# A change to a kernel

A Trainium2 kernel in Tile for eight cores. Each change is traced through the code before it is run; then its result is given, and at the end why.

## The inputs

From the reference program:

~~~python
D_MODEL = 2048
BATCH = 1
SEQ = 512
DEPTH = 2
N_EVEN = (DEPTH + 1) // 2
N_ODD = DEPTH // 2
RMS_EPS = 1e-6
DA_HEADS = 8
DA_QK_DIM = 64
DA_V_DIM = 2 * DA_QK_DIM
DA_WIDTH = DA_HEADS * DA_V_DIM
DA_QK_WIDTH = DA_HEADS * 2 * DA_QK_DIM
DA_QBLOCK = 128
GD_HEADS = 8
GD_DK = 128
GD_DV = 128
GD_WIDTH = GD_HEADS * GD_DV
GD_QKV = 2 * GD_HEADS * GD_DK + GD_WIDTH
GD_CONV = 4
GD_CHUNK = 64
EVEN_MIX = DA_WIDTH + GD_WIDTH
EV_A_END = 2 * DA_QK_WIDTH + 2 * DA_WIDTH
EV_SPLITS = (DA_QK_WIDTH, 2 * DA_QK_WIDTH, 2 * DA_QK_WIDTH + DA_WIDTH, EV_A_END, EV_A_END + GD_QKV, EV_A_END + GD_QKV + GD_WIDTH, EV_A_END + GD_QKV + GD_WIDTH + GD_HEADS)
EVEN_IN = EV_A_END + GD_QKV + GD_WIDTH + 2 * GD_HEADS
SW_HEADS = 32
SW_KV_HEADS = 4
SW_GROUP = SW_HEADS // SW_KV_HEADS
SW_HEAD_DIM = 64
SW_WIDTH = SW_HEADS * SW_HEAD_DIM
SW_KV_WIDTH = SW_KV_HEADS * SW_HEAD_DIM
SW_WINDOW = 128
ODD_SPLITS = (SW_WIDTH, SW_WIDTH + SW_KV_WIDTH, SW_WIDTH + 2 * SW_KV_WIDTH)
def setup_float32(seed: int = 0) -> dict:
    key = jax.random.key(0)
    ks = jax.random.split(key, 21)
    f32 = jnp.float32
    d = D_MODEL
    def nrm(k, shape, s):
        return jax.random.normal(k, shape, f32) * s
    dt = jnp.exp(jax.random.uniform(ks[14], (N_EVEN, GD_HEADS), f32, math.log(1e-3), math.log(1e-1)))
    return {
        'x': nrm(ks[0], (BATCH, SEQ, d), 1.0),
        'c': nrm(ks[1], (BATCH, d), 1.0),
        'norm_w': 1.0 + nrm(ks[2], (DEPTH, d), 0.02),
        'ada_w': nrm(ks[3], (DEPTH, d, 3 * d), 0.5 * d ** -0.5),
        'ada_b': nrm(ks[4], (DEPTH, 3 * d), 0.02),
        'ev_w_in': nrm(ks[5], (N_EVEN, d, EVEN_IN), d ** -0.5),
        'ev_w_out': nrm(ks[6], (N_EVEN, EVEN_MIX, d), EVEN_MIX ** -0.5),
        'ev_lam_q1': nrm(ks[7], (N_EVEN, DA_QK_DIM), 0.1),
        'ev_lam_k1': nrm(ks[8], (N_EVEN, DA_QK_DIM), 0.1),
        'ev_lam_q2': nrm(ks[9], (N_EVEN, DA_QK_DIM), 0.1),
        'ev_lam_k2': nrm(ks[10], (N_EVEN, DA_QK_DIM), 0.1),
        'ev_diff_norm': 1.0 + nrm(ks[11], (N_EVEN, DA_V_DIM), 0.02),
        'ev_conv_w': nrm(ks[12], (N_EVEN, GD_CONV, GD_QKV), GD_CONV ** -0.5),
        'ev_A_log': jnp.log(jax.random.uniform(ks[13], (N_EVEN, GD_HEADS), f32, 1.0, 16.0)),
        'ev_dt_bias': dt + jnp.log(-jnp.expm1(-dt)),
        'ev_delta_norm': 1.0 + nrm(ks[15], (N_EVEN, GD_DV), 0.02),
        'od_w_in': nrm(ks[16], (N_ODD, d, ODD_IN), d ** -0.5),
        'od_w_out': nrm(ks[17], (N_ODD, SW_WIDTH, d), SW_WIDTH ** -0.5),
        'od_sinks': nrm(ks[18], (N_ODD, SW_HEADS), 0.5),
        'final_norm_w': 1.0 + nrm(ks[19], (d,), 0.02),
    }
def setup_float32(seed=0):
    import zlib
    import numpy as np
    out = dict(_drawn_inputs(seed))
    spreads = {}
    factors = {'norm_w': 8.0,
     'ada_b': 3.316,
     'ev_lam_q1': 64.0,
     'ev_lam_k1': 64.0,
     'ev_lam_q2': 8.0,
     'ev_lam_k2': 8.0,
     'ev_diff_norm': 8.0,
     'ev_A_log': 3.03,
     'ev_delta_norm': 8.0,
     'od_sinks': 64.0,
     'final_norm_w': 8.382}
    for name, (base, spread) in spreads.items():
        noise = np.random.default_rng([zlib.crc32(name.encode()), seed]).standard_normal(out[name].shape)
        drawn = base * np.exp(spread * noise) if base else spread * noise
        out[name] = jnp.asarray(drawn.astype(out[name].dtype))
    for name, factor in factors.items():
        out[name] = (out[name] * factor).astype(out[name].dtype)
    return out
def setup_inputs():
    return {k: jnp.asarray(v).astype(jnp.bfloat16) for k, v in setup_float32(0).items()}
~~~

## The kernel

This version passes the check below. Parts that the changes do not touch are left out, as marked.

~~~python
import numpy as np
import ml_dtypes
import concourse.bass as bass
import concourse.tile as tile
from concourse import mybir
BF = mybir.dt.bfloat16
F = mybir.dt.float32
U16 = mybir.dt.uint16
H = mybir.dt.float16
ACT = mybir.ActivationFunctionType
ALU = mybir.AluOpType
AX = mybir.AxisListType.X
GROUPS = [list(range(8))]
EPS = 1e-6
D = 2048
T = 512
KT = 16
NB = 4
def input_shard_spec():
    eight = ("core_a", "core_b", "hbm")
    return {
        "c": (None, eight),
        "ada_w": (None, eight, None),
        "ev_w_out": (None, None, eight),
        "od_w_out": (None, None, eight),
    }
# ... lines 27 to 31 left out
        same = (i[:, None] // (2 * b)) == (i[None, :] // (2 * b))
# ... lines 33 to 73 left out
def kernel(tc: tile.TileContext, ins: dict, outs: list) -> None:
    nc = tc.nc
    out = outs[0]
    V, S, G, PE, SP = nc.vector, nc.scalar, nc.gpsimd, nc.tensor, nc.sync
# ... lines 78 to 86 left out
        def __init__(self, e):
            self.e = e
        def __getattr__(self, name):
            f = getattr(self.e, name)
            if not callable(f):
                return f
            def call(*a, **k):
                r = f(*a, **k)
                if pinned[0] and hasattr(r, "ins"):
                    tc.keep_in_program_order(r)
                return r
            return call
    V, S, G, PE = Eng(V), Eng(S), Eng(G), Eng(PE)
# ... lines 100 to 102 left out
    with contextlib.ExitStack() as es:
# ... lines 104 to 110 left out
        pacc = es.enter_context(tc.psum_pool(name="pacc", bufs=2))
# ... lines 112 to 114 left out
        def ct(shape, dt, name):
            return cst.tile(shape, dt, name=name)
        ph_ = {}
        def wt(shape, dt, name, tag=None):
            return ph_["wk"].tile(shape, dt, name=name, tag=tag or name)
        class _Rot:
            def tile(self, shape, dt, name, tag):
                return ph_["rot"].tile(shape, dt, name=name, tag=tag)
        rot = _Rot()
        def open_phase(name):
            if "es" in ph_:
                ph_["es"].close()
            e = contextlib.ExitStack()
            ph_["wk"] = e.enter_context(tc.tile_pool(name="wk" + name, bufs=1, reuse_waits="tile"))
            ph_["rot"] = e.enter_context(tc.tile_pool(name="rot" + name, bufs=2, reuse_waits="tile"))
            ph_["es"] = e
        def mt(shape, dt, name):
            return mid.tile(shape, dt, name=name)
        def acc(shape=(128, 512), dt=F):
            return pacc.tile(list(shape), dt, name="acc", tag="acc")
        def trp(shape, dt=H):
            return ptr.tile(list(shape), dt, name="trp", tag="trp")
        def dp(shape, dt=F):
            return pd.tile(list(shape), dt, name="dp", tag="dp")
        def lt(shape, dt, name, tag=None):
            return late.tile(shape, dt, name=name, tag=tag or name)
        def gp(shape, dt=F):
            return pg.tile(list(shape), dt, name="gp", tag="gp")
        cT = ct([128, 2], BF, "cT")
        SP.dma_start(out=cT[:], in_=ins["c"][0, :].rearrange("(k p) -> p k", p=128))
        adaw = ins["ada_w"]
        def load_ada(layer, part):
            t = ap_.tile([128, 2, D], BF, name="ada", tag="ada")
            SP.dma_start(out=t[:], in_=adaw[layer, :, part * D:(part + 1) * D].rearrange("(k p) c -> p k c", p=128))
            return t
        pack = ct([128, pack_np.shape[1]], BF, "pack")
        ident = pack[:, 0:128]
        SP.dma_start(out=pack[:, 0:128], in_=pack_d[:, 0:128])
        rows = ct([128, 128], BF, "rows")
        S.dma_start(out=rows[0:32, :], in_=ins["norm_w"][:, :].rearrange("l (k p) -> (l k) p", p=128))
        S.dma_start(out=rows[32:128, :], in_=ins["ada_b"][:, :].rearrange("l (k p) -> (l k) p", p=128))
# ... lines 156 to 159 left out
        S.dma_start(out=fpack[:], in_=fpack_d[:, :])
        xt = []
        for tb in range(NB):
            t = big.tile([128, D], BF, name=f"x{tb}", tag=f"C{tb}")
# ... lines 164 to 168 left out
        def wcol(src, base, width, tilecols, mult=None):
            mult = width if mult is None else mult
            SP.dma_start(
                out=tilecols,
                in_=src[0, :, bass.ds(pid * mult + base, width)].rearrange("(k p) c -> p k c", p=128),
            )
        evw = ins["ev_w_in"]
        odw = ins["od_w_in"]
        w_bq = wp.tile([128, KT, 128], BF, name="w_bq", tag="w4")
        w_bkv = wp.tile([128, 2, KT, 128], BF, name="w_bkv", tag="w8b")
        w_bk, w_bv = w_bkv[:, 0], w_bkv[:, 1]
        w_aqk = wp.tile([128, 2, KT, 128], BF, name="w_aqk", tag="w8")
        w_aq, w_ak = w_aqk[:, 0], w_aqk[:, 1]
        w_nat = wp.tile([128, KT, 384], BF, name="w_nat", tag="w12")
# ... lines 183 to 213 left out
        def late_loads():
            r = [load_ada(0, 2), load_ada(1, 0)]
            w_eo = wp.tile([128, KT, 256], BF, name="w_eo", tag="w_eo")
            SP.dma_start(out=w_eo[:], in_=ins["ev_w_out"][0, :, :].rearrange("(k p) c -> p k c", p=128))
            r += [load_ada(1, 1), load_ada(1, 2)]
            SP.dma_start(out=xown[:], in_=ins["x"][0, :, bass.ds(pid * 256, 256)].rearrange("(t p) c -> p t c", p=128))
            SP.dma_start(out=swc[:], in_=sw_d[bass.ds(pid, 1), :, :, :].rearrange("o a b c -> (o a) b c"))
            SP.dma_start(out=swk[:], in_=swk_d[:, :])
            SP.dma_start(out=sinka[:], in_=sink_d[bass.ds(pid, 1), :, :].rearrange("o p h -> (o p) h"))
            SP.dma_start(out=fw[:], in_=ins["final_norm_w"][bass.ds(pid * 256, 256)].rearrange("(o c) -> o c", o=1).partition_broadcast(128))
            return r, w_eo
        def layer1_loads():
            w_okk = wp.tile([128, KT, 128], BF, name="w_okk", tag="w4")
            w_ov = wp.tile([128, KT, 64], BF, name="w_ov")
            w_oq = wp.tile([128, KT, 256], BF, name="w_oq", tag="w8b")
            w_oz = wp.tile([128, KT, 256], BF, name="w_oz", tag="w8")
            half = pid >> 1
            for i_ in range(2):
                SP.dma_start(out=w_okk[:, :, i_ * 64:(i_ + 1) * 64], in_=odw[0, :, bass.ds(half * 64 + 2048, 64)].rearrange("(k p) c -> p k c", p=128))
            SP.dma_start(out=w_ov[:], in_=odw[0, :, bass.ds(half * 64 + 2304, 64)].rearrange("(k p) c -> p k c", p=128))
            wcol(odw, 0, 256, w_oq[:])
            wcol(odw, 2560, 256, w_oz[:])
            return w_okk, w_ov, w_oq, w_oz
# ... lines 237 to 241 left out
        G.memset(ones_b[:], 1.0)
        def rsqrt(dst, src, scale, shape):
            n = shape[1]
            G.tensor_scalar(dst, src, scale, EPS, op0=ALU.mult, op1=ALU.add)
            G.tensor_tensor(dst, dst, nh[:, 0:n], op=ALU.pow)
# ... lines 247 to 254 left out
        identh = ct([128, 128], H, "identh")
# ... lines 256 to 263 left out
        def gemv(dst_ps, col0, ada):
            for j in range(KT):
                for k in range(2):
                    PE.matmul(dst_ps[:, col0 + j, :], lhsT=ada[:, k, j * 128:(j + 1) * 128], rhs=cond[:, k, :], start=(k == 0), stop=(k == 1))
        def exchange(dst, src, nbytes_pat="R p f -> S p R f"):
            with tc.collective(replica_groups=GROUPS, shared_outs=[dst], sems=1) as cc:
                inc = cc.remote_dma_broadcast_einops(dst, src, remote_sem=cc.sems[0], repeat=nbytes_pat)
                cc.wait_inc(cc.sems[0], inc, acquire=[dst])
# ... lines 272 to 286 left out
        hTt = [big.tile([128, 4, T], H, name=f"hT{i}", tag=f"B{i}") for i in range(4)]
# ... lines 288 to 292 left out
        for tb in range(NB):
            jk = big.tile([128, D], BF, name=f"junk{tb}", tag=f"A{tb}")
# ... lines 295 to 310 left out
        hLt = [big.tile([128, 4, T], H, name=f"hL{i}", tag=f"A{i}") for i in range(4)]
# ... lines 312 to 314 left out
        hf_t = [ap_.tile([128, 4, T], F, name=f"hfa{i}", tag="ada") for i in range(2)]
        hf_t.append(wp.tile([128, 4, T], F, name="hfw", tag="w_eo"))
        hf_all = [hf_t[i // 4][:, i % 4, :] for i in range(12)]
        hf_all += [late.tile([128, T], F, name=f"hfl{i}", tag=t)[:] for i, t in enumerate(("kTa", "qTa", "rhs", "dnz"))]
        def low_part(k):
            dst = hL[k]
            if k % 8 in (2, 5, 7):
                G.tensor_scalar(hf_all[k], hf_all[k], sh0[:, k:k + 1], None, op0=ALU.add)
                G.tensor_tensor(dst, hf_all[k], hT[k], op=ALU.subtract)
            else:
                V.scalar_tensor_tensor(dst, hf_all[k], sh0[:, k:k + 1], hT[k], op0=ALU.add, op1=ALU.subtract)
# ... lines 326 to 339 left out
        def projT(w):
            a = acc()
            for i_, h in enumerate((hT, hL)):
                for k in range(KT):
                    PE.matmul(a[:], lhsT=w[:, k, :], rhs=h[k], start=(i_ == 0 and k == 0), stop=(i_ == 1 and k == KT - 1))
            return a
        cacc = {1: acc(), 0: acc(), 2: gp([128, T])}
        for k in range(KT):
            for s, w in ((1, w_bk), (0, w_bq), (2, w_bv)):
                PE.matmul(cacc[s][:], lhsT=w[:, k, :], rhs=hT[k], start=(k == 0), stop=(k == KT - 1))
        baps = gp([128, NB, 16])
        for k in range(KT):
            for tb in range(NB):
# ... lines 353 to 362 left out
        def conv_branch(s):
            a = cacc[s]
            S.activation(xp[:, s, 3:515], a[:], ACT.Copy)
            cps = gp([128, T])
            for j in range(4):
                PE.matmul(cps[:], lhsT=dg[:, s * 4 + j, :], rhs=xp[:, s, j:j + T], start=(j == 0), stop=(j == 3))
            th = rot.tile([128, T], F, name="cth_", tag="t2")
            S.activation(th[:], cps[:], ACT.Tanh, scale=8.0)
            V.scalar_tensor_tensor(gT[:, s, :], th[:], 1.0, cps[:], op0=ALU.add, op1=ALU.mult)
            if s < 2:
                S.activation(sq[:, s, :], gT[:, s, :], ACT.Square)
        conv_branch(1)
        conv_branch(0)
        conv_branch(2)
        ssps = gp([128, 2, 4])
        for s in range(2):
            for n in range(NB):
# ... lines 380 to 400 left out
        bet = ct([128, 4], F, "bet")
        S.activation(bet[:], ba[:, :, 0], ACT.Tanh, scale=0.5)
        sj = ct([128, 4], F, "sj")
        V.tensor_scalar(bet[:], bet[:], 1.0, 32.0, op0=ALU.add, op1=ALU.mult)
# ... lines 405 to 412 left out
        V.scalar_tensor_tensor(yab[:], ya[:], -1.0, ya[:], op0=ALU.mult, op1=ALU.max)
        S.activation(ey[:, 0:4], yab[:], ACT.Exp, scale=-1.0)
        eal = ct([128, 1], F, "eal")
        S.activation(eal[:], smf[:, 0:1], ACT.Exp)
# ... lines 417 to 421 left out
        V.tensor_scalar(gg[:], gg[:], eal[:, 0:1], -1.0, op0=ALU.mult, op1=ALU.mult)
        gcps = gp([128, 2, 4])
        PE.matmul(gcps[:, 0, :], lhsT=upf, rhs=gg[:], start=True, stop=True)
        PE.matmul(gcps[:, 1, :], lhsT=onesf, rhs=gg[:], start=True, stop=True)
# ... lines 426 to 442 left out
        V.tensor_scalar(ngc[:], gc[:, 0, :], -1.0, None, op0=ALU.mult)
        rowps = gp([128, NB, 128])
        PE.matmul(rowps[:].rearrange("p a b -> p (a b)"), lhsT=onesf, rhs=gup[:].rearrange("p a b -> p (a b)"), start=True, stop=True)
        PE.matmul(rowps[:], lhsT=ident, rhs=imask.unsqueeze(1).to_broadcast([128, NB, 128]), start=False, stop=True, skip_group_check=True)
# ... lines 447 to 450 left out
        for s in range(3):
            tp = trp([128, NB, 128])
            for n in range(NB):
                PE.transpose(tp[:, n, :], gT[:, s, n * 128:(n + 1) * 128], identh[:])
            t = (lt if s == 0 else wt)([128, NB, 128], H, f"nat{s}")
            if s == 0:
                S.activation(t[:], tp[:], ACT.Copy)
            else:
                V.tensor_copy(t[:], tp[:])
            nat.append(t)
        qn, kn, vn = nat
        rhs = lt([128, NB, 2, 128], H, "rhs")
        kd = lt([128, NB, 128], H, "kd")
        for n in range(NB):
            V.tensor_scalar(rhs[:, n, 0, :], vn[:, n, :], irk[:, n:n + 1], None, op0=ALU.mult)
            V.tensor_scalar(rhs[:, n, 1, :], kn[:, n, :], eg[:, n:n + 1], None, op0=ALU.mult)
            V.tensor_scalar(kd[:, n, :], kn[:, n, :], edec[:, n:n + 1], None, op0=ALU.mult)
        kkps = gp([128, NB, 128])
        qkps = gp([128, NB, 128])
        for n in range(NB):
            sl = slice(n * 128, (n + 1) * 128)
# ... lines 472 to 481 left out
        def m1_part(i_):
            m1ps = dp([128, 16, 2])
            gemv(m1ps, 0, ada_late[i_])
            V.tensor_reduce(m1[:, 16 * i_:16 * i_ + 16], m1ps[:], axis=AX, op=ALU.add)
        m1_part(0)
        m1_part(1)
        def rep2(m):
            return m.unsqueeze(1).to_broadcast([128, 2, 128])
        def hn(hf, t):
            return t[:, 2 * hf:2 * hf + 2, :]
        X, Y = [None, None], [None, None]
        for hf in range(2):
            Y[hf] = lrot.tile([128, 2, 128], H, name=f"Y{hf}", tag=f"Y{hf}")
            V.tensor_tensor(Y[hf][:], hn(hf, Nm), rep2(pack[:, 128:256]), op=ALU.mult)
            V.tensor_tensor(Y[hf][:], Y[hf][:], rep2(ident), op=ALU.add)
            tp = trp([128, 2, 128])
            for n in range(2):
                PE.transpose(tp[:, n, :], Y[hf][:, n, :], identh[:])
            X[hf] = lrot.tile([128, 2, 128], H, name=f"X{hf}", tag=f"X{hf}")
            S.activation(X[hf][:], tp[:], ACT.Copy)
        for lv in range(1, 7):
            for hf in range(2):
                q2 = gp([128, 2, 128])
                for n in range(2):
                    PE.matmul(q2[:, n, :], lhsT=Nm[:, 2 * hf + n, :], rhs=X[hf][:, n, :], start=True, stop=True)
                Q = lrot.tile([128, 2, 128], H, name=f"Q{hf}", tag=f"Q{hf}")
                V.tensor_tensor(Q[:], q2[:], rep2(pack[:, 128 * (1 + lv):128 * (2 + lv)]), op=ALU.mult)
                yps = gp([128, 2, 128])
                for n in range(2):
                    PE.matmul(yps[:, n, :], lhsT=Q[:, n, :], rhs=Y[hf][:, n, :], start=True, stop=True)
                if lv < 6:
                    xps = gp([128, 2, 128])
                    PE.matmul(xps[:].rearrange("p a b -> p (a b)"), lhsT=ident, rhs=X[hf][:].rearrange("p a b -> p (a b)"), start=True, stop=True)
                    for n in range(2):
                        PE.matmul(xps[:, n, :], lhsT=Y[hf][:, n, :], rhs=Q[:, n, :], start=False, stop=True, skip_group_check=True)
                    X[hf] = lrot.tile([128, 2, 128], H, name=f"X{hf}", tag=f"X{hf}")
                    S.activation(X[hf][:], xps[:], ACT.Copy)
                Yn = lrot.tile([128, 2, 128], H, name=f"Y{hf}", tag=f"Y{hf}")
                V.tensor_tensor(Yn[:], yps[:], Y[hf][:], op=ALU.add)
# ... lines 521 to 523 left out
        for n in range(NB):
            uw = gp([128, 256])
            PE.matmul(uw[:], lhsT=Y[n // 2][:, n % 2, :], rhs=rhs[:, n, :, :].rearrange("p a b -> p (a b)"), start=True, stop=True)
            V.tensor_scalar(un[:, n, :], uw[:, 0:128], sj[:, n:n + 1], None, op0=ALU.mult)
            S.activation(wn[:, n, :], uw[:, 128:256], ACT.Copy, scale=sjn[:, n:n + 1])
        m1_part(2)
        m1_part(3)
        AT = lt([128, NB, 128], H, "AT")
        GT = lt([128, NB, 128], H, "GT")
        St = [None]
        oF = ap_.tile([128, NB, 2, 128], F, name="oF", tag="ada")
        ss2 = [ct([128, 2], F, f"ss2_{n}") for n in range(NB)]
        def gdn_pre(n):
            if n < NB - 1:
                kda = gp([128, 128])
                PE.matmul(kda[:], lhsT=wn[:, n, :], rhs=kd[:, n, :], start=True, stop=True)
                V.scalar_tensor_tensor(AT[:, n, :], identf, gl[:, n:n + 1], kda[:], op0=ALU.mult, op1=ALU.add)
            gps = gp([128, 128])
            PE.matmul(gps[:], lhsT=qn[:, n, :], rhs=egd[:, n, :], start=True, stop=False)
            PE.matmul(gps[:], lhsT=wn[:, n, :], rhs=qkm[:, n, :], start=False, stop=True)
            S.activation(GT[:, n, :], gps[:], ACT.Copy)
        def gdn_seq(n):
            if n < NB - 1:
                sps = gp([128, 128])
                PE.matmul(sps[:], lhsT=kd[:, n, :], rhs=un[:, n, :], start=True, stop=(n == 0))
                if n > 0:
                    PE.matmul(sps[:], lhsT=AT[:, n, :], rhs=St[n][:], start=False, stop=True)
                st = lt([128, 128], H, f"st{n}")
                V.tensor_copy(st[:], sps[:])
                St.append(st)
            ops = gp([128, 128])
            PE.matmul(ops[:], lhsT=qkm[:, n, :], rhs=un[:, n, :], start=True, stop=(n == 0))
            if n > 0:
                PE.matmul(ops[:], lhsT=GT[:, n, :], rhs=St[n][:], start=False, stop=True)
            S.activation(oF[:, n, 1, :], ops[:], ACT.Copy, scale=rq[:, n:n + 1])
            jk2 = lrot.tile([128, 128], BF, name="jk2", tag="jk2")
            S.activation(jk2[:], ops[:], ACT.Square, scale=rq[:, n:n + 1], accum_out=ss2[n][:, 1:2])
        SK = lt([128, 2, T], H, "SK", "kTa")
        SQ = lt([128, 2, T], H, "SQ", "qTa")
        KL = lt([128, T], H, "KL")
        half = (slice(0, 64), slice(64, 128))
        a = projT(w_ak)
        for m in range(2):
            S.activation(SK[half[m], m, :], a[half[m], :], ACT.Copy)
            V.tensor_tensor(KL[half[m], :], a[half[m], :], SK[half[m], m, :], op=ALU.subtract)
            V.tensor_copy(SK[half[1 - m], m, :], SK[half[m], m, :])
        a = projT(w_aq)
        for m in range(2):
            S.activation(SQ[half[m], m, :], a[half[m], :], ACT.Copy)
            V.tensor_tensor(SQ[half[1 - m], m, :], a[half[m], :], SQ[half[m], m, :], op=ALU.subtract)
        daB = ct([128, T], F, "daB")
        bps = trp([128, T], F)
        PE.matmul(bps[:], lhsT=dac[:, 0:128], rhs=dac[:, 512:1024], start=True, stop=True)
        PE.matmul(bps[:, 384:512], lhsT=ident, rhs=causal, start=False, stop=True, skip_group_check=True)
        S.activation(daB[:], bps[:], ACT.Copy)
        lps_ = {}
        def log_pe(qb):
            nk = (qb + 1) * 128
            qs = slice(qb * 128, nk)
            lps_[qb] = []
            for m in range(2):
                sps = dp([128, T])
                PE.matmul(sps[:, 0:nk], lhsT=SQ[:, m, qs], rhs=SK[:, m, 0:nk], start=True, stop=True)
                PE.matmul(sps[:, 0:nk], lhsT=SQ[half[m], m, qs], rhs=KL[half[m], 0:nk], start=False, stop=True, skip_group_check=True)
                lps_[qb].append(sps)
        def log_sm(qb):
# ... lines 590 to 593 left out
            for m in range(2):
# ... lines 595 to 598 left out
                p = lrot.tile([128, T], H, name=f"p{m}", tag=f"p{m}")
                S.activation(p[:, 0:nk], sps[:, 0:nk], ACT.Exp, bias=mx[:, m:m + 1], scale=-1.0, accum_out=lsum[:, m:m + 1])
                pm.append(p)
            return pm, lsum
        def da_am(qb, pm, lsum):
            nk = (qb + 1) * 128
            rl = ct([128, 2], F, f"rl{qb}")
            V.reciprocal(rl[:], lsum[:])
            cc_ = ct([128, 1], F, f"cc{qb}")
            V.scalar_tensor_tensor(cc_[:], lsum[:, 0:1], nlam[:, 0:1], rl[:, 1:2], op0=ALU.mult, op1=ALU.mult)
            am = lrot.tile([128, T], H, name="am", tag="am")
            V.scalar_tensor_tensor(am[:, 0:nk], pm[1][:, 0:nk], cc_[:, 0:1], pm[0][:, 0:nk], op0=ALU.mult, op1=ALU.add)
            return am, rl
        def da_tr(qb, am):
            tp = trp([128, NB, 128])
            for kb in range(qb + 1):
                PE.transpose(tp[:, kb, :], am[:, kb * 128:(kb + 1) * 128], identh[:])
            aT = lt([128, qb + 1, 128], H, f"aT{qb}")
            S.activation(aT[:, 0:qb + 1, :], tp[:, 0:qb + 1, :], ACT.Copy)
            return aT
        def da_out(qb, aT, rl):
            oy = gp([128, 128])
            ops = oy[:]
            for kb in range(qb + 1):
                PE.matmul(ops, lhsT=aT[:, kb, :], rhs=va[:, kb, :], start=(kb == 0), stop=(kb == qb))
            S.activation(oF[:, qb, 0, :], ops, ACT.Copy, scale=rl[:, 0:1])
            jk2 = lrot.tile([128, 128], BF, name="jk2", tag="jk2")
            S.activation(jk2[:], ops, ACT.Square, scale=rl[:, 0:1], accum_out=ss2[qb][:, 0:1])
        r2s = [ct([128, 2], F, f"r2_{n}") for n in range(NB)]
        def fin_a(n):
            V.tensor_scalar(r2s[n][:], ss2[n][:], 1.0 / 128, EPS, op0=ALU.mult, op1=ALU.add)
            tc.keep_in_program_order(G.tensor_tensor(r2s[n][:], r2s[n][:], nh[:, 0:2], op=ALU.pow))
        def fin_b(n, yt):
            yn = lrot.tile([128, 2, 128], H, name="yn", tag="yn")
            tp = acc([128, 2, 128], H)
            for i_ in range(2):
                V.scalar_tensor_tensor(yn[:, i_, :], oF[:, n, i_, :], r2s[n][:, i_:i_ + 1], dnz[:, n, i_, :], op0=ALU.mult, op1=ALU.mult)
            for i_ in range(2):
                PE.transpose(tp[:, i_, :], yn[:, i_, :], identh[:])
            V.tensor_copy(yt[:], tp[:])
        nrs = ct([128, 2, 128], H, "nrs")
        V.tensor_scalar(nrs[:, 0, :], nrm[:, 0, :], 0.4, None, op0=ALU.mult)
# ... lines 641 to 644 left out
        def nat_mm(tb, k0, k1):
            if k0 == 0:
                nat_acc[tb] = acc([128, 384])
            a = nat_acc[tb]
            for k in range(k0, k1):
                PE.matmul(a[:], lhsT=hT[k][:, tb * 128:(tb + 1) * 128], rhs=w_nat[:, k, :], start=(k == 0), stop=(k == KT - 1))
        def nat_ev(tb):
            a = nat_acc[tb]
            S.activation(va[:, tb, :], a[:, 0:128], ACT.Copy)
            zt = rot.tile([128, 256], F, name="zt", tag="x1")
            S.activation(zt[:], a[:, 128:384], ACT.Tanh, scale=0.5)
            V.scalar_tensor_tensor(dnz[:, tb, :, :].rearrange("p a b -> p (a b)"), zt[:], 1.0, a[:, 128:384], op0=ALU.add, op1=ALU.mult)
            V.tensor_tensor(dnz[:, tb, :, :], dnz[:, tb, :, :], nrs[:], op=ALU.mult)
        open_phase("C")
        w_okk, w_ov, w_oq, w_oz = layer1_loads()
        m1all = ct([128, 8, 64], F, "m1all")
        exchange(m1all[:], m1[:])
        xoT = wt([128, 2, T], BF, "xoT")
        for t in range(2):
            tp = trp([128, NB, 128], BF)
            for n in range(NB):
                PE.transpose(tp[:, n, :], xown[:, n, t * 128:(t + 1) * 128], ident)
            V.tensor_copy(xoT[:, t, :].rearrange("p (a b) -> p a b", a=NB), tp[:])
        def bcast(cc, i_, pairs):
            tot = 0
            for dst, src, pat in pairs:
                tot += cc.remote_dma_broadcast_einops(dst, src, remote_sem=cc.sems[i_], repeat=pat)
                tc.keep_in_program_order(cc.last_trigger)
            cc.wait_inc(cc.sems[i_], tot, acquire=[d for d, _, _ in pairs])
        P4, P3 = "R p t f -> S p R t f", "R p f -> S p R f"
        yall = [big.tile([128, 8, 2, 128], H, name=f"yall{n}", tag=f"C{n}") for n in range(NB)]
        uall = [big.tile([128, 8, 2, 128], H, name=f"uall{n}", tag=f"A{n}") for n in range(NB)]
        sall = [ct([128, 8], F, f"sall{n}") for n in range(NB)]
        x1n = wt([128, NB, 256], H, "x1n")
        with tc.collective(replica_groups=GROUPS, shared_outs=[t[:] for t in yall + uall] + [t[:] for t in sall], sems=8) as cc:
            def send(n):
                yt = mid.tile([128, 2, 128], H, name=f"yt{n}")
                fin_b(n, yt)
                bcast(cc, n, [(yall[n][:], yt[:], P4)])
            def op_mm(n):
                a = acc([128, 2, 128])
                for t in range(2):
                    i_ = 0
                    for src in (1, 0):
                        for r in range(8):
                            PE.matmul(a[:, t, :], lhsT=w_eo[:, src * 8 + r, t * 128:(t + 1) * 128], rhs=yall[n][:, r, src, :], start=(i_ == 0), stop=(i_ == 15))
                            i_ += 1
                return a
            def op_u(n, a):
                x1 = rot.tile([128, 2, 128], F, name="x1", tag="x1")
                u = mid.tile([128, 2, 128], H, name=f"u{n}")
                sq1 = rot.tile([128, 2, 128], BF, name="sq1", tag="sq1")
                for t in range(2):
                    V.scalar_tensor_tensor(x1[:, t, :], a[:, t, :], md["g0"][:, t:t + 1], xoT[:, t, n * 128:(n + 1) * 128], op0=ALU.mult, op1=ALU.add)
                for t in range(2):
                    V.tensor_scalar(u[:, t, :], x1[:, t, :], md["sc1"][:, t:t + 1], None, op0=ALU.mult)
                inc = cc.remote_dma_broadcast_einops(uall[n][:], u[:], remote_sem=cc.sems[4 + n], repeat=P4)
                tc.keep_in_program_order(cc.last_trigger)
                S.activation(sq1[:], x1[:], ACT.Square)
                x1h = rot.tile([128, 2, 128], H, name="x1h", tag="x1h")
                S.activation(x1h[:], x1[:], ACT.Copy)
                return inc, sq1, x1h
            def op_s(n, inc, sq1, x1h):
                s1ps = gp([128, 1])
                for t in range(2):
                    PE.matmul(s1ps[:], lhsT=sq1[:, t, :], rhs=ones_b[:], start=(t == 0), stop=(t == 1))
                s1 = ct([128, 1], F, f"s1_{n}")
                V.tensor_copy(s1[:], s1ps[:])
                inc += cc.remote_dma_broadcast_einops(sall[n][:], s1[:], remote_sem=cc.sems[4 + n], repeat="R p f -> S p (R f)")
                tc.keep_in_program_order(cc.last_trigger)
                cc.wait_inc(cc.sems[4 + n], inc, acquire=[uall[n][:], sall[n][:]])
                tp = trp([128, 2, 128])
                for t in range(2):
                    PE.transpose(tp[:, t, :], x1h[:, t, :], identh[:])
                S.activation(x1n[:, n, :].rearrange("p (a b) -> p a b", a=2), tp[:], ACT.Copy)
                return s1
            md = {}
            prs, st8 = {}, {}
            def proj_b(n):
                U = [uall[n][:, k // 2, k % 2, :] for k in range(KT)]
                aB = gp([128, 192])
                for k in range(KT):
                    PE.matmul(aB[:, 0:128], lhsT=w_okk[:, k, :], rhs=U[k], start=(k == 0), stop=True, skip_group_check=True)
                    PE.matmul(aB[:, 128:192], lhsT=U[k], rhs=w_ov[:, k, :], start=False, stop=True, skip_group_check=True)
                st8[n] = aB
            def proj_a(n):
                U = [uall[n][:, k // 2, k % 2, :] for k in range(KT)]
                aA = acc([128, 4, 128])
                for k in range(KT):
                    for g in range(4):
                        PE.matmul(aA[:, g, :], lhsT=groups[g][:, k, :], rhs=U[k], start=(k == 0 and g == 0), stop=True, skip_group_check=True)
                prs[n] = aA
            lb = []
            def mods():
                m1r = ct([128, 64], F, "m1r")
                V.tensor_reduce(m1r[:], m1all[:].rearrange("p r f -> p f r"), axis=AX, op=ALU.add)
                V.tensor_tensor(m1r[:], m1r[:], rowsT[:, 64:128], op=ALU.add)
                sc1 = ct([128, 16], F, "sc1")
                V.scalar_tensor_tensor(sc1[:], m1r[:, 32:48], 1.0, nwT[1], op0=ALU.add, op1=ALU.mult)
                own = ct([128, 3, 2], F, "own")
                V.tensor_copy(own[:, 0, :], m1r[:, bass.ds(vpid * 2, 2)])
                V.tensor_copy(own[:, 1, :], m1r[:, bass.ds(vpid * 2 + 48, 2)])
                V.tensor_copy(own[:, 2, :], sc1[:, bass.ds(vpid * 2, 2)])
                g0own, g1own, sc1own = own[:, 0, :], own[:, 1, :], own[:, 2, :]
                sh1 = ct([128, 16, 2], H, "sh1")
                V.tensor_copy(sh1[:, :, 0], m1r[:, 16:32])
                V.tensor_tensor(sh1[:, :, 1], m1r[:, 16:32], sh1[:, :, 0], op=ALU.subtract)
                g1d = wt([128, 2, 128], F, "g1d")
                for t in range(2):
                    V.tensor_scalar(g1d[:, t, :], identf, g1own[:, t:t + 1], None, op0=ALU.mult)
                grp = trp([128, 256], F)
                PE.matmul(grp[:], lhsT=onesf, rhs=g1d[:].rearrange("p a b -> p (a b)"), start=True, stop=True)
                g1row = ct([128, 256], F, "g1row")
                V.tensor_copy(g1row[:], grp[:])
                md.update(g0=g0own, sc1=sc1own, sh1=sh1, g1row=g1row)
            def key_bias(pr):
                lps = gp([128, 2, 256])
                PE.matmul(lps[:], lhsT=ident, rhs=wmask.unsqueeze(1).to_broadcast([128, 2, 256]), start=True, stop=True)
                for hh in range(2):
                    PE.matmul(lps[:, hh, :], lhsT=swc[:, pr + 2 * hh, :], rhs=swk[:], start=False, stop=True, skip_group_check=True)
                t_ = lt([128, 2, 256], F, f"lb{pr}", ("kTa", "qTa")[pr])
                S.activation(t_[:], lps[:], ACT.Copy)
                lb.append(t_)
            mss, ris, rrows, irhs = [], [], [], []
            def row_scale(n):
                ms = ct([128, 2], F, f"ms{n}")
                ri = ct([128, 2], F, f"ri{n}")
                V.tensor_reduce(ms[:, 0:1], sall[n][:], axis=AX, op=ALU.add)
                V.tensor_scalar(ms[:, 1:2], ms[:, 0:1], 1.0 / D, EPS, op0=ALU.mult, op1=ALU.add)
                G.tensor_tensor(ri[:, 0:1], ms[:, 1:2], nh[:, 0:1], op=ALU.pow)
                mss.append(ms)
                ris.append(ri)
            def rows1(n):
                rd = rot.tile([128, 2, 128], H, name="rd", tag="rd")
                V.tensor_scalar(rd[:, 0, :], identh[:], ris[n][:, 0:1], None, op0=ALU.mult)
                V.tensor_scalar(rd[:, 1, :], identh[:], ris[n][:, 0:1], mss[n][:, 1:2], op0=ALU.mult, op1=ALU.mult)
                rps = gp([128, 2, 128])
                PE.matmul(rps[:].rearrange("p a b -> p (a b)"), lhsT=onesh[:], rhs=rd[:].rearrange("p a b -> p (a b)"), start=True, stop=True)
                rrow = wt([128, 128], F, f"rrow{n}")
                S.activation(rrow[:], rps[:, 0, :], ACT.Copy)
                irh = wt([2, 128], H, f"irh{n}")
                S.activation(irh[:], rps[0:2, 1, :], ACT.Copy)
                rrows.append(rrow)
                irhs.append(irh)
            lg, am, aT = {}, {}, {}
            def A2(n):
                am[n] = da_am(n, *lg[n])
            def B(n):
                aT[n] = da_tr(n, am[n][0])
            def C(n):
                da_out(n, aT[n], am[n][1])
                fin_a(n)
            def L(n):
                lg[n] = log_sm(n)
            log_pe(0)
            L(0)
            nat_mm(0, 0, KT)
            nat_ev(0)
            nat_mm(1, 0, KT)
            pinned[0] = True
            log_pe(1)
            A2(0)
            B(0)
            gdn_seq(0)
            nat_mm(2, 0, 3)
            L(1)
            C(0)
            gdn_pre(1)
            nat_ev(1)
            log_pe(2)
            gdn_seq(1)
            send(0)
            nat_mm(2, 3, 7)
            A2(1)
            B(1)
            L(2)
            nat_mm(2, 7, 11)
            C(1)
            gdn_pre(2)
            log_pe(3)
            gdn_seq(2)
            send(1)
            nat_mm(2, 11, KT)
            A2(2)
            B(2)
            L(3)
            nat_ev(2)
            nat_mm(3, 0, 4)
            C(2)
            gdn_pre(3)
            gdn_seq(3)
            nat_mm(3, 4, 10)
            A2(3)
            B(3)
            send(2)
            nat_mm(3, 10, KT)
            mods()
            nat_ev(3)
            C(3)
            oa = op_mm(0)
            send(3)
            us = op_u(0, oa)
            for n in range(1, NB):
                oa = op_mm(n)
                op_s(n - 1, *us)
                if n < 3:
                    key_bias(n - 1)
                us = op_u(n, oa)
            sh1 = md["sh1"]
            groups = [w_oq[:, :, 0:128], w_oq[:, :, 128:256], w_oz[:, :, 0:128], w_oz[:, :, 128:256], w_okk[:]]
            shps = gp([128, 5, 2])
            for g, w in enumerate(groups):
                for k in range(KT):
                    PE.matmul(shps[:, g, :], lhsT=w[:, k, :], rhs=sh1[:, k, :], start=(k == 0), stop=(k == KT - 1))
            vbps = gp([2, 64])
            for k in range(KT):
                PE.matmul(vbps[:], lhsT=sh1[:, k, :], rhs=w_ov[:, k, :], start=(k == 0), stop=(k == KT - 1))
            s1 = op_s(3, *us)
            row_scale(0)
            bc = ct([128, 5], F, "bc")
            V.tensor_reduce(bc[:], shps[:], axis=AX, op=ALU.add)
            bch = ct([128, 2, 5], H, "bch")
            V.tensor_copy(bch[:, 0, :], bc[:])
            V.tensor_tensor(bch[:, 1, :], bc[:], bch[:, 0, :], op=ALU.subtract)
            proj_b(0)
            row_scale(1)
            row_scale(2)
            tp = trp([2, 5, 128])
            for g in range(5):
                PE.transpose(tp[:, g, :], bch[:, :, g], identh[:])
            bl = ct([2, 5, 128], H, "bl")
            V.tensor_copy(bl[:], tp[:])
            vb = ct([2, 64], H, "vb")
            V.tensor_copy(vb[:], vbps[:])
            rows1(0)
            proj_a(0)
            row_scale(3)
            for n in range(1, NB):
                rows1(n)
            pinned[0] = False
        w_oo = wp.tile([128, KT, 256], BF, name="w_oo", tag="w12")
        V.tensor_copy(w_oo[:, 0, 0:1], s1[:])
        SP.dma_start(out=w_oo[:], in_=ins["od_w_out"][0, :, :].rearrange("(k p) c -> p k c", p=128))
        g1row = md["g1row"]
        sks = ct([128, 4], F, "sks")
        V.scalar_tensor_tensor(sks[:], smf[:, 2:6], -1.0, sinka[:], op0=ALU.mult, op1=ALU.subtract)
        y1all = [big.tile([128, 8, 2, 128], H, name=f"y1all{n}", tag=f"B{n}") for n in range(NB)]
        fall = [ap_.tile([128, 2, 8, 256], BF, name=f"fall{n}", tag="ada") for n in range(2)]
        fall = [fall[n // 2][:, n % 2] for n in range(NB)]
        fsall = [ct([128, 8], F, f"fsall{n}") for n in range(NB)]
        kTs, vns = [], []
        with tc.collective(replica_groups=GROUPS, shared_outs=[t[:] for t in y1all] + fall + [t[:] for t in fsall], sems=8) as cc:
            def evac(n):
                aA, aB, rrow, irh = prs[n], st8[n], rrows[n], irhs[n]
                PE.matmul(aB[:, 0:128], lhsT=bl[:, 4, :], rhs=irh[:], start=False, stop=True, skip_group_check=True)
                PE.matmul(aB[:, 128:192], lhsT=irh[:], rhs=vb[:], start=False, stop=True, skip_group_check=True)
                for g in range(4):
                    PE.matmul(aA[:, g, :], lhsT=bl[:, g, :], rhs=irh[:], start=False, stop=True, skip_group_check=True)
                kT = wt([128, 128], H, f"kT{n}")
                V.tensor_tensor(kT[:], aB[:, 0:128], rrow[:], op=ALU.mult)
                kTs.append(kT)
                vn1 = wt([128, 64], H, f"vn1_{n}")
                S.activation(vn1[:], aB[:, 128:192], ACT.Copy, scale=ris[n][:, 0:1])
                vns.append(vn1)
                qT1 = rot.tile([128, 2, 128], H, name="qT1", tag="qT1")
                rb2 = rrow[:].unsqueeze(1).to_broadcast([128, 2, 128])
                V.tensor_tensor(qT1[:], aA[:, 0:2, :], rb2, op=ALU.mult)
                zz = rot.tile([128, 2, 128], F, name="zz", tag="zz")
                V.tensor_tensor(zz[:], aA[:, 2:4, :], rb2, op=ALU.mult)
                szT = rot.tile([128, 2, 128], F, name="szT", tag="szT")
                S.activation(szT[:], zz[:], ACT.Tanh, scale=0.5)
                prs[n] = qT1, zz, szT
            def gate(n):
                qT1, zz, szT = prs[n]
                V.scalar_tensor_tensor(szT[:], szT[:], 1.0, zz[:], op0=ALU.add, op1=ALU.mult)
            pws = {}
            def scores(n):
                lo = 128 if n == 0 else 0
                b0 = lo // 128
                qT1 = prs[n][0]
                ps_ = rot.tile([128, 4, 256], H, name="pw", tag="pw")
                pws[n] = ps_
                mx = ct([128, 4], F, f"mw{n}")
                ls1 = ct([128, 4], F, f"lw{n}")
                nm = ct([128, 4], F, f"nm{n}")
                lgt = []
                for pr in range(2):
                    sps = dp([128, 2, 256])
                    for hh in range(2):
                        hp = pr * 64
                        for b in range(b0, 2):
                            PE.matmul(sps[:, hh, b * 128:(b + 1) * 128], lhsT=qT1[hp:hp + 64, hh, :], rhs=kTs[n - 1 + b][hp:hp + 64, :], start=True, stop=True)
                    lgt.append(sps)
                for pr in range(2):
                    sps = lgt[pr]
                    for hh in range(2):
                        h = pr + 2 * hh
                        V.tensor_tensor_reduce(sps[:, hh, lo:], sps[:, hh, lo:], lb[pr][:, hh, lo:], -0.125, sks[:, h:h + 1], ALU.add, ALU.min, nm[:, h:h + 1])
                        S.activation(ps_[:, h, lo:], sps[:, hh, lo:], ACT.Exp, bias=nm[:, h:h + 1], scale=-1.0, accum_out=ls1[:, h:h + 1])
                V.tensor_tensor(mx[:], nm[:], sks[:], op=ALU.subtract)
                S.activation(mx[:], mx[:], ACT.Exp)
                V.tensor_tensor(ls1[:], ls1[:], mx[:], op=ALU.add)
                V.reciprocal(ls1[:], ls1[:])
                for h in range(4):
                    V.tensor_scalar(ps_[:, h, lo:], ps_[:, h, lo:], ls1[:, h:h + 1], None, op0=ALU.mult)
            def transp(n):
                b0 = 1 if n == 0 else 0
                pT = rot.tile([128, 2, 4, 128], H, name="pT", tag="pT")
                tp = trp([128, 2, 4, 128])
                for b in range(b0, 2):
                    for h in range(4):
                        PE.transpose(tp[:, b, h, :], pws[n][:, h, b * 128:(b + 1) * 128], identh[:])
                if b0 == 0:
                    S.activation(pT[:, 0], tp[:, 0], ACT.Copy)
                V.tensor_copy(pT[:, 1], tp[:, 1])
                pws[n] = pT
            def values(n):
                b0 = 1 if n == 0 else 0
                pT, szT = pws[n], prs[n][2]
                y1 = mid.tile([128, 2, 128], H, name=f"y1_{n}")
                for par in range(2):
                    op_ = gp([128, 2, 128])
                    o = op_[par * 64:(par + 1) * 64]
                    for b in range(b0, 2):
                        PE.matmul(o, lhsT=vns[n - 1 + b][:], rhs=pT[:, b, par::2, :], start=(b == b0), stop=(b == 1))
                    V.scalar_tensor_tensor(y1[par * 64:(par + 1) * 64], o, 0.5, szT[par * 64:(par + 1) * 64], op0=ALU.mult, op1=ALU.mult)
                bcast(cc, n, [(y1all[n][:], y1[:], P4)])
            oac = {}
            def out_mm(n, k0, k1):
                if k0 == 0:
                    oac[n] = acc([128, 256])
                for k in range(k0, k1):
                    PE.matmul(oac[n][:], lhsT=y1all[n][:, k // 2, k % 2, :], rhs=w_oo[:, k, :], start=(k == 0), stop=(k == KT - 1))
            def out_post(n):
                x2 = rot.tile([128, 256], F, name="x2", tag="x2")
                V.tensor_tensor(x2[:], oac[n][:], g1row[:], op=ALU.mult)
                V.tensor_tensor(x2[:], x2[:], x1n[:, n, :], op=ALU.add)
                jk3 = rot.tile([128, 256], BF, name="jk3", tag="sq1")
                sfs = ct([128, 1], F, f"sf{n}")
                S.activation(jk3[:], x2[:], ACT.Square, accum_out=sfs[:])
                sf = mid.tile([128, 256], BF, name=f"sfx{n}")
                V.tensor_tensor(sf[:], x2[:], fw[:], op=ALU.mult)
                bcast(cc, 4 + n, [(fall[n], sf[:], P3), (fsall[n][:], sfs[:], "R p f -> S p (R f)")])
            def final(n):
                rf = ct([128, 2], F, f"rf{n}")
                V.tensor_reduce(rf[:, 0:1], fsall[n][:], axis=AX, op=ALU.add)
                rsqrt(rf[:, 1:2], rf[:, 0:1], 1.0 / D, [128, 1])
                V.tensor_scalar(fall[n], fall[n], rf[:, 1:2], None, op0=ALU.mult)
                SP.dma_start(out=out[0, n * 128:(n + 1) * 128, :], in_=fall[n].rearrange("p a b -> p (a b)"))
            pinned[0] = True
            evac(0)
            proj_b(1)
            gate(0)
            for n in range(NB):
                scores(n)
                if n + 1 < NB:
                    proj_a(n + 1)
                else:
                    out_mm(n - 1, 0, KT)
                    out_post(n - 1)
                transp(n)
                if n + 1 < NB:
                    evac(n + 1)
                if 0 < n < NB - 1:
                    out_mm(n - 1, 0, 8)
                values(n)
                if n + 1 < NB:
                    gate(n + 1)
                if n + 2 < NB:
                    proj_b(n + 2)
                if 0 < n < NB - 1:
                    out_mm(n - 1, 8, KT)
                    out_post(n - 1)
            final(0)
            final(1)
            out_mm(3, 0, KT)
            out_post(3)
            final(2)
            final(3)
            pinned[0] = False
        ph_["es"].close()
~~~

## The check

Each version is built for the chip and then run in the instruction-level simulator with its race detector on. The run must end, and the outputs must be finite and agree with the reference within bounds. A version can fail by a data race, a semaphore race, a deadlock, NaN or inf, wrong values, a read of memory that it has not written, or a refusal by the build. The simulator fills memory that was never written with NaN and refuses most reads of bytes that still belong to an earlier tile. Tile gives a tile its slot at its first write; tiles of one tag take their slots in the order in which the code first writes them, while other ready work may be reordered; a deadlock over slots is found when the kernel is built.

## Change 1, to the kernel above

~~~diff
--- before.py
+++ after.py
@@ -818,6 +818,7 @@
             A2(1)
             B(1)
             L(2)
+            mods()
             nat_mm(2, 7, 11)
             C(1)
             gdn_pre(2)
@@ -833,49 +834,55 @@
             C(2)
             gdn_pre(3)
             gdn_seq(3)
+            groups = [w_oq[:, :, 0:128], w_oq[:, :, 128:256], w_oz[:, :, 0:128], w_oz[:, :, 128:256], w_okk[:]]
+            sh1 = md["sh1"]
+            shps = gp([128, 5, 2])
+            vbps = gp([2, 64])
+            def shift_mm(g):
+                for k in range(KT):
+                    if g < 5:
+                        PE.matmul(shps[:, g, :], lhsT=groups[g][:, k, :], rhs=sh1[:, k, :], start=(k == 0), stop=(k == KT - 1))
+                    else:
+                        PE.matmul(vbps[:], lhsT=sh1[:, k, :], rhs=w_ov[:, k, :], start=(k == 0), stop=(k == KT - 1))
+            for g in range(3):
+                shift_mm(g)
             nat_mm(3, 4, 10)
             A2(3)
             B(3)
             send(2)
+            for g in range(3, 6):
+                shift_mm(g)
             nat_mm(3, 10, KT)
-            mods()
             nat_ev(3)
             C(3)
             oa = op_mm(0)
             send(3)
             us = op_u(0, oa)
-            for n in range(1, NB):
-                oa = op_mm(n)
-                op_s(n - 1, *us)
-                if n < 3:
-                    key_bias(n - 1)
-                us = op_u(n, oa)
-            sh1 = md["sh1"]
-            groups = [w_oq[:, :, 0:128], w_oq[:, :, 128:256], w_oz[:, :, 0:128], w_oz[:, :, 128:256], w_okk[:]]
-            shps = gp([128, 5, 2])
-            for g, w in enumerate(groups):
-                for k in range(KT):
-                    PE.matmul(shps[:, g, :], lhsT=w[:, k, :], rhs=sh1[:, k, :], start=(k == 0), stop=(k == KT - 1))
-            vbps = gp([2, 64])
-            for k in range(KT):
-                PE.matmul(vbps[:], lhsT=sh1[:, k, :], rhs=w_ov[:, k, :], start=(k == 0), stop=(k == KT - 1))
-            s1 = op_s(3, *us)
-            row_scale(0)
             bc = ct([128, 5], F, "bc")
             V.tensor_reduce(bc[:], shps[:], axis=AX, op=ALU.add)
             bch = ct([128, 2, 5], H, "bch")
             V.tensor_copy(bch[:, 0, :], bc[:])
             V.tensor_tensor(bch[:, 1, :], bc[:], bch[:, 0, :], op=ALU.subtract)
-            proj_b(0)
+            for n in range(1, NB):
+                oa = op_mm(n)
+                if n == 3:
+                    proj_b(0)
+                op_s(n - 1, *us)
+                if n < 3:
+                    key_bias(n - 1)
+                us = op_u(n, oa)
+                if n == 1:
+                    tp = trp([2, 5, 128])
+                    for g in range(5):
+                        PE.transpose(tp[:, g, :], bch[:, :, g], identh[:])
+                    bl = ct([2, 5, 128], H, "bl")
+                    V.tensor_copy(bl[:], tp[:])
+                    vb = ct([2, 64], H, "vb")
+                    V.tensor_copy(vb[:], vbps[:])
+            s1 = op_s(3, *us)
+            row_scale(0)
             row_scale(1)
             row_scale(2)
-            tp = trp([2, 5, 128])
-            for g in range(5):
-                PE.transpose(tp[:, g, :], bch[:, :, g], identh[:])
-            bl = ct([2, 5, 128], H, "bl")
-            V.tensor_copy(bl[:], tp[:])
-            vb = ct([2, 64], H, "vb")
-            V.tensor_copy(vb[:], vbps[:])
             rows1(0)
             proj_a(0)
             row_scale(3)
@@ -940,6 +947,8 @@
                     for hh in range(2):
                         h = pr + 2 * hh
                         V.tensor_tensor_reduce(sps[:, hh, lo:], sps[:, hh, lo:], lb[pr][:, hh, lo:], -0.125, sks[:, h:h + 1], ALU.add, ALU.min, nm[:, h:h + 1])
+                    for hh in range(2):
+                        h = pr + 2 * hh
                         S.activation(ps_[:, h, lo:], sps[:, hh, lo:], ACT.Exp, bias=nm[:, h:h + 1], scale=-1.0, accum_out=ls1[:, h:h + 1])
                 V.tensor_tensor(mx[:], nm[:], sks[:], op=ALU.subtract)
                 S.activation(mx[:], mx[:], ACT.Exp)
@@ -989,8 +998,11 @@
                 rf = ct([128, 2], F, f"rf{n}")
                 V.tensor_reduce(rf[:, 0:1], fsall[n][:], axis=AX, op=ALU.add)
                 rsqrt(rf[:, 1:2], rf[:, 0:1], 1.0 / D, [128, 1])
-                V.tensor_scalar(fall[n], fall[n], rf[:, 1:2], None, op0=ALU.mult)
-                SP.dma_start(out=out[0, n * 128:(n + 1) * 128, :], in_=fall[n].rearrange("p a b -> p (a b)"))
+                fl = fall[n].rearrange("p a b -> p (a b)")
+                V.tensor_scalar(fl[:, 0:1280], fl[:, 0:1280], rf[:, 1:2], None, op0=ALU.mult)
+                S.activation(fl[:, 1280:], fl[:, 1280:], ACT.Copy, scale=rf[:, 1:2])
+                SP.dma_start(out=out[0, n * 128:(n + 1) * 128, 0:1280], in_=fl[:, 0:1280])
+                nc.scalar.dma_start(out=out[0, n * 128:(n + 1) * 128, 1280:], in_=fl[:, 1280:])
             pinned[0] = True
             evac(0)
             proj_b(1)
@@ -1000,21 +1012,23 @@
                 if n + 1 < NB:
                     proj_a(n + 1)
                 else:
-                    out_mm(n - 1, 0, KT)
-                    out_post(n - 1)
+                    out_mm(1, 0, KT)
+                    out_mm(2, 0, KT)
                 transp(n)
                 if n + 1 < NB:
                     evac(n + 1)
-                if 0 < n < NB - 1:
-                    out_mm(n - 1, 0, 8)
+                if n == 2:
+                    out_mm(0, 0, 8)
                 values(n)
                 if n + 1 < NB:
                     gate(n + 1)
                 if n + 2 < NB:
                     proj_b(n + 2)
-                if 0 < n < NB - 1:
-                    out_mm(n - 1, 8, KT)
-                    out_post(n - 1)
+                if n == 2:
+                    out_mm(0, 8, KT)
+                if n == 3:
+                    for m in range(3):
+                        out_post(m)
             final(0)
             final(1)
             out_mm(3, 0, KT)
~~~

### Trace

1. Hunks in order.
 - Hunk 1: `mods()` moves up to after `L(2)`. It touches `m1all`, `trp`, `g1d` and `md`.
 - Hunk 2: the shift matmuls (`shps`, `vbps`, tag `gp`) move into the layer-0 tail. The `bc`/`bch` work follows `op_u(0)`, the `bl`/`vb` work goes into trip n=1, and `proj_b(0)` goes into trip n=3.
 - Hunk 3: in `scores` the two reductions precede the two Exps on `sps` (tag `dp`).
 - Hunk 4: `final` splits into columns 0:1280 on V and 1280: on S, with two output DMAs.
 - Hunk 5: in the last loop `out_mm(0)` moves from trip 1 to trip 2. `out_mm(1)` and `out_mm(2)` go to trip 3, and all three `out_post` calls follow `values(3)` (tag `acc`).

2. Hunk 1: does `mods()` read anything not yet written? `m1all` comes from `exchange(m1all[:], m1[:])`, coded before the pinned section, with its wait acquiring `m1all`. `m1_part(0..3)` are coded earlier still. For its data each core's send needs only its own `m1`, so it waits for no data from a later stage of another core. The `grp` matmul takes `trp` after `B(1)`, whose tile is read by an S copy with nothing later ahead of it. On V, `L(2)` needs `log_pe(2)`, which is earlier on PE. This one closes.

3. Hunk 2, names. `groups`, `sh1`, `shps` and `vbps` are defined before `shift_mm(0)`, and `sh1` was put in `md` by `mods()`. `bl`, `vb` and `s1` are set before `evac` and the `w_oo` line use them. The weights come from `layer1_loads()`, issued before the pinned section.

4. Hunk 2, `gp` slots: can `shps` and `vbps`, held longer, starve the ring? The depth of `pg` is on a left-out line, but the old code bounds it. There `shps`, `vbps` and the `s1ps` of `op_s(3)` were live together before `bc` read `shps`, so there are at least 3 slots.
 - At `C(3)`: `shps`, `vbps`, `oy`. That makes three, and the earlier `ops` of `gdn_seq(3)` is released by S reads that precede.
 - After `bc`, `shps` is free. In trip n=1, `s1ps` and `lps` join `vbps`. Three again, with `oy` released by S.
 - After the `vb` copy, `vbps` is free. In trip n=3, `aB` is held and `s1ps` comes and goes.

 A strict rotation would give `lps` the slot of `vbps`. But the old code held `aB` of `proj_b(0)` across four `rows1` tiles, which a rotation of three could not survive, and Tile allocates from a free pool. The ring suffices.

5. Hunk 2, PSUM accumulation. Columns g=0..2 of `shps` finish all 16 k before g=3 starts. The Trainium skill's page "PSUM — Partial Sum Buffer" says the first matmul's flag clears bits, not data, over the bank, so finished columns keep their values. No two groups are open at once in the bank of `shps`.

6. Hunk 2, `proj_b(0)` at n=3. It reads `uall[0]`, and `wait_inc(cc.sems[4], ...)` stands in `op_s(0)`, called at n=1. Every core sends its `u` and `s1` for n=0 before its own `proj_b(0)`. The semaphore totals are unchanged.

7. Hunk 3. For one `pr`, V reduces columns hh=0, then hh=1, of `sps` in place. S then reads each with its own `nm[:, h:h+1]`. The dependency from V's write to S's read of `sps` is by bank, and two engines on one bank of one tile are serialised by Tile. Values are the same as before.

8. Hunk 4. `fl` is 2048 bf16 columns, and 0:1280 plus 1280:2048 cover it once. S takes `scale=rf[:, 1:2]`, a [128,1] fp32 operand, which ACTIVATE accepts. `nc.scalar.dma_start` bypasses the `Eng` wrapper, so it is not pinned, but its data dependency on the S write is still tracked. The output regions are disjoint.

9. Hunk 5, `acc` slots, with `pacc = ... bufs=2` printed. The accumulators by hand:
 - Trip 0: `proj_a(1)` takes a slot, and `evac(1)` reads and frees it. `out_mm` does not run.
 - Trip 1: the same with `proj_a(2)` and `evac(2)`. The condition `n == 2` is false.
 - Trip 2: `proj_a(3)` takes a slot, freed by the readers in `evac(3)`. Then `out_mm(0, 0, 8)` does `oac[0] = acc([128, 256])`, and `out_mm(0, 8, KT)` finishes it. No `out_post` runs in this trip, so `oac[0]` stays live: one slot.
 - Trip 3: after `scores(3)`, `out_mm(1, 0, KT)` takes `oac[1]`: two slots, both live. `out_mm(2, 0, KT)` then asks for a third `acc` tile.

10. Can a slot come free before that third first write? The only reader of `oac[0]` is `V.tensor_tensor(x2[:], oac[n][:], g1row[:], op=ALU.mult)` in `out_post(0)`, called under `if n == 3: for m in range(3)`, after `values(3)`. The reader of `oac[1]` comes later still. `aA` of `proj_a(3)` is already free and counts for nothing.

11. Could `out_post(0)` be moved ahead by the scheduler? `pinned[0] = True` stands before `evac(0)` and is reset only after `final(3)`, so every V and PE instruction here goes through `keep_in_program_order`. On V, before `out_post(0)`, stand `V.tensor_copy(pT[:, 1], tp[:, 1])` of `transp(3)` and the two products of `values(3)`. That copy needs the `PE.transpose` calls of `transp(3)`. On PE those transposes stand behind `out_mm(2, 0, KT)`. The ring is therefore:
 - PE's first matmul of `out_mm(2)` waits for the slot of `oac[0]`.
 - That slot waits for V's read in `out_post(0)`.
 - V's read waits for V's copy in `transp(3)`.
 - The copy waits for PE's transposes, which wait behind `out_mm(2)`.

 The cycle is closed within one core and does not depend on timing.

12. How did the old order avoid it? There `out_post(n - 1)` followed each `out_mm(n - 1, 8, KT)` in the same trip, so one `oac` at a time was live beside one `aA`. The change holds three accumulators in two slots.

13. Weighing. Steps 2 to 8 turn up no fault. Steps 9 to 11 give a certain slot deadlock on printed lines: `bufs=2`, three live `acc` tiles, and program order kept on both engines. A cycle over slots is found when the kernel is built, before any simulation. The forecast is a deadlock at the first write of `oac[2]`.

Verdict before the run: it deadlocks (chance of passing: 3 in 100).

### Result

The version deadlocked.

~~~text
concourse.bass_interp.DeadlockException: Deadlock detected!
Tile acc_2725 (needed by I-2726, InstMatmult from kernel.py::94) is waiting for a slot of tag 'acc' (without tag= or offset=, a tile's tag is its name) of pool 'pacc' (bufs=2); all of that tag's slots are held by acc_2649, acc_2708.
If the tiles on a line above must be live at the same time, raise bufs= for their tag or give some of them another tag.
Core 0, ins I-2727, InstMatmult from kernel.py::94 deadlocked waiting for instruction I-2726, InstMatmult from kernel.py::94 to start in instruction I-2727
Core 0, ins I-2728, InstMatmult from kernel.py::94 deadlocked waiting for instruction I-2727, InstMatmult from kernel.py::94 to start in instruction I-2728
Core 0, ins I-2736, InstMatmult from kernel.py::94 deadlocked waiting for instruction I-2735, InstMatmult from concourse/kernels/
~~~

## Trying a fix

Steps 9 to 11 found this fault. `acc_2725` is `oac[2]`, first written at I-2726; the holders `acc_2649` and `acc_2708` are `oac[0]` and `oac[1]`. A repair must read `oac[0]` earlier: `out_post(0)` at the end of trip 2 leaves both early trip-3 products in place.

~~~diff
--- before.py
+++ after.py
@@ -1027,6 +1027,7 @@
                 if n == 2:
                     out_mm(0, 8, KT)
+                    out_post(0)
                 if n == 3:
-                    for m in range(3):
+                    for m in range(1, 3):
                         out_post(m)
             final(0)
~~~

`out_post(0)` now needs only PE work of trip 2, so `oac[0]` frees its slot before `oac[2]` asks. `oac[1]` and `oac[2]` fill the two slots, and `out_mm(3)` follows the read in `out_post(1)`. Sends still precede their dependents on every core. PE's order had already been placed through the layer-0 tail; the risk left is a race or wrong value there or in the split `final`, which the build's deadlock hid. Chance of passing: 88 in 100.

The patched version passed the check.

The pass confirms that reading `oac[0]` in trip 2 breaks the ring; the other hunks were not tested alone, and the patched version was not run on a chip. The patch cures the fault. It gives up one post of three after `values(3)`: `out_post(0)` now precedes `scores(3)` on V. "A repair must read `oac[0]` earlier" is too strong: `out_mm(2, 0, KT)` could instead move behind `out_post(0)` in trip 3. A third slot would break the ring too, but it needs a free PSUM bank, and the printed code does not show one. `out_post(0)` directly before `out_mm(2, 0, KT)` would also serve.

## Why change 1 failed

The rule that decides the case: `pacc` is opened with `bufs=2`, a tile takes its slot at its first write, and the slot comes free only after its last use, here the read in `out_post`. Before the change, each `out_post(n - 1)` stood directly behind the end of its own `out_mm`, so no later accumulator was first written ahead of that reader.

On a chip. The build stops while the instructions are being ordered, so no program exists and nothing reaches a chip.

The trace in hindsight. The forecast was right, and steps 9 to 11 decided it. Those steps hold.

Step 4 rested on the unprinted depth of `pg`, inferred from the old code. Step 2 leaned on `L(2)`, whose `log_sm` is partly left out, without saying so. The patched version keeps hunks 1 to 4 of change 1, so its pass shows that they stand together in the simulator, `proj_b(0)` and the split `final` included; it does not prove each alone or the depth that step 4 inferred. The trace named no second fault, and the run showed none.

To carry over. When a change defers the readers of PSUM accumulators past further matmuls, count, at each new first write, the tiles of that tag whose last read is still to come, the new tile included, and compare with `bufs=`. If they exceed it, follow the pinned order on each engine to see whether the first reader stands behind the waiting write.
